# A change to a kernel

A Trainium2 kernel in raw Bass. Each change is traced through the code before it is run; then its result is given, and at the end why.

## The inputs

From the reference program:

~~~python
D_MODEL = 2048
BATCH = 1
SEQ = 512
DEPTH = 1
CHUNK = 64
D_MIX = D_MODEL
ATTN_WIDTH = D_MIX // 2
SSD_WIDTH = D_MIX - ATTN_WIDTH
ATTN_HEAD_DIM = 128
ATTN_Q_HEADS = ATTN_WIDTH // ATTN_HEAD_DIM
ATTN_KV_HEADS = 2
ROPE_THETA = 500000.0
ROPE_PARTIAL_DIV = 4
IDX_HEADS = 16
IDX_HEAD_DIM = 64
IDX_TOPK_MAX = 256
Q_BLOCK = 128
SSD_HEAD_DIM = 64
SSD_HEADS = SSD_WIDTH // SSD_HEAD_DIM
SSD_GROUPS = 4
SSD_HEADS_PER_GROUP = SSD_HEADS // SSD_GROUPS
SSD_STATE = 128
SSD_CONV = 4
SSD_CHUNK = CHUNK
SSD_XBC_WIDTH = SSD_WIDTH + 2 * SSD_GROUPS * SSD_STATE
DEEPNORM_ALPHA = (2.0 * DEPTH) ** 0.25
DEEPNORM_BETA = (8.0 * DEPTH) ** -0.25
LN_EPS = 1e-5
RMS_EPS = 1e-5
IN_WIDTHS = (
    ATTN_Q_HEADS * ATTN_HEAD_DIM,
    ATTN_KV_HEADS * ATTN_HEAD_DIM,
    ATTN_KV_HEADS * ATTN_HEAD_DIM,
    ATTN_WIDTH,
    IDX_HEADS * IDX_HEAD_DIM,
    IDX_HEAD_DIM,
    IDX_HEADS,
    SSD_WIDTH,
    SSD_XBC_WIDTH,
    SSD_HEADS,
)
IN_TOTAL = sum(IN_WIDTHS)
VALUE_COL = 2
def setup_inputs(seed=0):
    out = dict(first_inputs(seed))
    for name, value in second_inputs(seed + 1).items():
        if name != "x":
            out[name + "_2"] = value
    return out
def setup_inputs(seed=0):
    import zlib
    import numpy as np
    out = dict(_drawn_inputs(seed))
    spreads = {}
    factors = {'conv_b': 7.585,
     'ln_b': 3.834,
     'norm1_g_2': 5.291,
     'gm_norm_g_2': 8.0,
     'gm_bs_2': 4.269,
     'q_norm_g_2': 8.0,
     'k_norm_g_2': 8.0,
     'out_norm_g_2': 6.091,
     'norm2_g_2': 4.954,
     'b_group_2': 8.0,
     'b_route_2': 8.0}
    for name, (base, spread) in spreads.items():
        noise = np.random.default_rng([zlib.crc32(name.encode()), seed]).standard_normal(out[name].shape)
        drawn = base * np.exp(spread * noise) if base else spread * noise
        out[name] = __import__('jax').numpy.asarray(drawn.astype(out[name].dtype))
    for name, factor in factors.items():
        out[name] = (out[name] * factor).astype(out[name].dtype)
    return out
~~~

## The kernel

This version passes the check below. Parts that the changes do not touch are left out, as marked.

~~~python
import concourse.bass as bass
from concourse import mybir
from contextlib import ExitStack
import numpy as np
F32 = mybir.dt.float32
I32 = mybir.dt.int32
ALU = mybir.AluOpType
ACT = mybir.ActivationFunctionType
AX = mybir.AxisListType
P = 128
S = 512
D = 2048
TT = S // P
KD = D // P
BLK = 64
NE, NG, EPG, DE = 32, 4, 8, 256
NOVER = 16
KEPT, TWINS = 3, 2
TWIN_AT = (10, 18)
NST = NE + TWINS
NCOL = NST + NOVER + 2
# ... lines 22 to 40 left out
TURN_OF.update({n: n for n in range(NST, NCOL)})
def host_constants():
# ... lines 43 to 53 left out
    parts = {
        "ident": (p == f),
# ... lines 56 to 66 left out
        "pick_no": (tok[:, None, :] + np.array([1.0, 1.0 + S])[None, :, None]).reshape(P, 2 * TT),
        "half_off": p // BLK - 2.0,
        "row_no": p,
        "nowhere": 4.0 * S * 8 + 2.0 * p,
# ... lines 71 to 73 left out
        "turn_no": np.broadcast_to(np.array([TURN_OF[c] for c in range(NCOL)], np.float32)[None, :], (P, NCOL)),
# ... lines 75 to 86 left out
    def do(self, ins, sem=None, value=None):
        if sem is None:
            self.n += 1
            ins.then_inc(self.own, 1)
            self.last = (self.own, self.n)
        else:
            if value is None:
                value = self.counts[sem.name] = self.counts.get(sem.name, 0) + 1
            ins.then_inc(sem, 1)
            self.last = (sem, value)
    def settle(self):
        self.eng.wait_ge(*self.last)
def program(nc, a, out):
    ctx = ExitStack()
    with ctx:
        def sb(name, shape, dt=F32):
            return ctx.enter_context(nc.sbuf_tensor(name, shape, dt))
        sems = {}
        def sem(name):
            if name not in sems:
                sems[name] = ctx.enter_context(nc.semaphore(name))
            return sems[name]
# ... lines 109 to 112 left out
        RA = sb("RA", [P, 10240])
        RG = sb("RG", [P, 6144])
        cst = sb("cst", [P, CONST.shape[1]])
        C = {k: cst[:, i:j] for k, (i, j) in COLS.items()}
        ident = C["ident"]
        ps = [ctx.enter_context(nc.psum_tensor(f"bank{i}", [P, 512], F32)) for i in range(8)]
# ... lines 119 to 153 left out
        kiT = sb("kiT", [P, S])[:, :]
# ... lines 155 to 180 left out
        def tri(part, j):
            return part[:, off[j]:off[j] + S - P * j]
        hsq = RA[:, 5376:5888].rearrange("p (t e) -> p t e", t=TT)
        gate = RG[:, 4096:6144]
        gate2 = RA[:, 7680:8704]
        gtmp = RA[:, 2048:2560]
        homes = [RX[:, 0:4096], RX[:, 4096:8192], RG[:, 0:4096], RW[:, 0:4096], RW[:, 4096:8192], RM[:, 0:4096], RM[:, 4096:8192], RH[:, 0:4096], RH[:, 4096:8192]]
        pieces = [x[:, 2048 * s:2048 * s + 2048] for x in homes for s in range(2)]
        GATE0, UP0, GATE1, UP1, DOWN0, DOWN1 = range(6)
        def half_in(n):
            return pieces[n % PIECES].rearrange("p (j n) -> p j n", j=8)
        def half_out(n):
            return pieces[n % PIECES]
        xg = [RA[:, b:b + 1024] for b in (2048, 3072, 8704)]
        xgx = [x.rearrange("p (q j) -> p j q", j=8) for x in xg]
        xgT = [RG[:, 4096 + 1024 * u:4096 + 1024 * (u + 1)].rearrange("p (j h s) -> p j h s", j=8, h=2) for u in range(2)]
        yb = [RA[:, 1024 * u:1024 * u + 1024] for u in range(2)]
        xmul = RA[:, 4096:5120].rearrange("p (j h s) -> p j h s", j=8, h=2)
        GUs = [RA[:, 5632 + 256 * u:5888 + 256 * u] for u in range(2)]
        SGt = [RA[:, 5120 + 128 * u:5248 + 128 * u].rearrange("p (m s) -> p m s", m=2) for u in range(2)]
        hb = [RA[:, 5376 + 128 * u:5504 + 128 * u].rearrange("p (m s) -> p m s", m=2) for u in range(2)]
        Hh = RH[:, :].rearrange("p (t h q j) -> p t h j q", t=TT, h=2, j=8)
# ... lines 203 to 208 stand in the diff
        flat = SM[:, :, :].rearrange("p t e -> p (t e)")
        t1, Gm = flat[:, 0:256], flat[:, 256:384]
        dtb = sb("dtb", [P, 16])
        alog = sb("alog", [P, 16])
        dsk = sb("dsk", [P, 16])
        packrow = sb("packrow", [108, P])
        pack = sb("pack", [P, 108])
        dtx = RA[:, 9984:10048].rearrange("p (t h) -> p t h", t=TT)
        dmx = RA[:, 10048:10112].rearrange("p (t h) -> p t h", t=TT)
        dna = RA[:, 10112:10176].rearrange("p (t h) -> p t h", t=TT)
        dt_ = sb("dt_", [P, TT, 16])
        dtA = sb("dtA", [P, TT, 16])
        ea = alog
        nacum = sb("nacum", [P, TT, 16])
        tot = sb("tot", [P, TT, 16])
        dec = sb("dec", [P, TT, 16])
        eac = sb("eac", [P, TT, 16])
        cdec = sb("cdec", [P, TT, 16])
        ss = sb("ss", [P, 32])
# ... lines 228 to 236 left out
        MV = sb("MV", [P, 6, KD])
# ... lines 238 to 263 left out
        e2v = sb("e2v", [P, TT])
        E1 = RA[:, 6512:6640].rearrange("p (t e) -> p t e", t=TT)
        E2 = RA[:, 6640:6768].rearrange("p (t e) -> p t e", t=TT)
        EM = RA[:, 6768:6896].rearrange("p (t e) -> p t e", t=TT)
        E12 = RA[:, 6512:6768].rearrange("p (k t e) -> p k t e", k=2, t=TT)
        prod = RA[:, 7200:7456].rearrange("p (k t e) -> p k t e", k=2, t=TT)
        cnt = RA[:, 7456:7680].rearrange("p (e n) -> p e n", n=7)
        passed = RA[:, 6144:6200].rearrange("p (m n) -> p m n", n=7)
        over_of = RA[0:1, 6400:6400 + NOVER * NE].rearrange("p (b e) -> p b e", e=NE)
        spent = [x[:, :, :].rearrange("p t h -> p (t h)") for x in (dt_, dtA, nacum, tot)]
        nbk, bend = spent[2][:, 0:NE], spent[2][:, NE:2 * NE]
        rank_, full64, slot, blk = (spent[3][:, 8 * n:8 * n + 8] for n in range(4))
        twin, dyn, upto_e, held = (RA[:, b:b + NE] for b in (7344, 7376, 7408, 7200))
        later = spent[3][:, 32:64]
        per_e = RA[:, 7232:7328].rearrange("p (v e) -> p v e", v=3)
        dots = RG[:, 4096:4864].rearrange("p (v m e) -> p v m e", v=3, e=NE)
        E8 = RA[:, 6512:6768].rearrange("p (m e) -> p m e", e=NE)
        dot = RA[:, 7200:7224].rearrange("p (v m) -> p v m", v=3)
        perm_of, permf = RA[:, 6512:6544], RA[:, 6544:6545]
        permi = sb("permi", [P, 1], I32)
# ... lines 284 to 290 stand in the diff
        first_rs = cdec[:, 0, 0:KEPT]
        found = RA[:, 7456:7456 + 3 * NCOL].rearrange("p (v b) -> p v b", v=3)
        slot_w, slot_rs = found[:, 1], found[:, 2]
        turn_of, is_later, pick_dest = (RA[:, 7620 + 8 * n:7628 + 8 * n] for n in range(3))
        OSB = RA[:, 0:1024].rearrange("p (m s) -> p m s", m=8)
        wab = sb("wab", [P, 2 * TT])
        blke = RA[0:1, 6912:6912 + NOVER]
        blki = sb("blki", [1, NOVER], I32)
        nbi = sb("nbi", [1, 1], I32)
        IDX = [sb(f"IDX{u}", [P, 1], I32) for u in range(2)]
        ODX = [sb(f"ODX{u}", [P, 2], I32) for u in range(2)]
        WDX = [sb(f"WDX{u}", [P, 2]) for u in range(2)]
        SDX = [sb(f"SDX{u}", [P, 1]) for u in range(2)]
        rows_d = nc.dram_tensor("rows_d", (TT * 16, P), F32, kind="Internal").ap()
        gates_d = nc.dram_tensor("gates_d", (2, D), F32, kind="Internal").ap()
        res_d = nc.dram_tensor("res_d", (S, D), F32, kind="Internal").ap()
        go_d = nc.dram_tensor("go_d", (P, 3, NOVER + 2), I32, kind="Internal").ap()
        slot_d = nc.dram_tensor("slot_d", (P, 3, NOVER + 2), F32, kind="Internal").ap()
        w_in, w_out, w_in2, w_out2 = a["w_in"][0], a["w_out"][0], a["w_in_2"][0], a["w_out_2"][0]
# ... lines 310 to 343 left out
        landed = [0, 0, 0, 0]
        slots_in_turn = [0, 1, 2, 3]
        for c, ch in enumerate(chunks):
            for q in loading(c, slots_in_turn[len(loads):len(loads) + len(quarters(c))]):
                s = slots_in_turn[len(loads)]
                landed[s] += 32 if ch[0] in ("small", "out2") else 16
                load_of[c, q] = (s, landed[s])
# ... lines 351 to 360 left out
        def left(c, name):
            if c in FAST_TAIL:
                if name[0] == "S":
# ... lines 364 to 367 left out
            if name[0] == "S":
# ... lines 369 to 447 left out
        def plan_inside(c):
            for kt in range(KD):
# ... lines 450 to 505 left out
                if t in LOGITS_AT:
                    for r in range(2):
                        plan(("S", LOGITS_AT[t], r), 4 + r)
# ... lines 509 to 549 left out
        def filled(eng, key):
            b, n = use[key]
            eng.wait_ge(bank_full[b], n + 1)
            return ps[b]
# ... lines 554 to 567 left out
        def column(n):
            return BLOCKS[n][1] if n < NST else n
# ... lines 570 to 573 left out
        landed_dense = [0] * 14 + landed
# ... lines 575 to 580 left out
        def _(sp):
# ... lines 582 to 605 left out
            ident_cols = slice(*COLS["ident"])
            sp.dma_start(ident, a["const"][:, ident_cols]).then_inc(sem("ident_landed"), 16)
# ... lines 608 to 673 left out
            for w in range(2):
                sp.wait_ge(sem(f"xg_landed{w}"), 16)
# ... lines 676 to 696 left out
            with sp.Fori(0, NOVER // 4) as i:
                with sp.If(i * 4 < over):
                    for w in range(4):
# ... lines 700 to 702 left out
                        sp.wait_ge(sem("half_up"), i * 4 + (NST + OVER_FREED[w]))
                        sp.dma_start(pieces[at[GATE0]], wgv[0][e]).then_inc(piece_landed[at[GATE0]], 16)
                        sp.dma_start(pieces[at[UP0]], wuv[0][e]).then_inc(piece_landed[at[UP0]], 16)
                        sp.wait_ge(sem("up_done"), i * 4 + (NST + OVER_FREED[w]))
                        sp.dma_start(pieces[at[GATE1]], wgv[1][e]).then_inc(piece_landed[at[GATE1]], 16)
                        sp.dma_start(pieces[at[UP1]], wuv[1][e]).then_inc(piece_landed[at[UP1]], 16)
                        sp.wait_ge(sem("down_done"), i * 4 + (NST + OVER_FREED[w]))
# ... lines 710 to 712 left out
        def _(pool):
# ... lines 714 to 752 left out
            def gather(w, index):
                pool.indirect_dma_start(out=xg[w], out_offset=None, in_=res_rows, in_offset=bass.IndirectOffsetOnAxis(ap=index, axis=0),
                                        bounds_check=2 * S - 1, oob_is_err=False).then_inc(sem(f"xg_landed{w}"), 16)
            def write(w, index):
                pool.indirect_dma_start(out=out_rows, out_offset=bass.IndirectOffsetOnAxis(ap=index, axis=0), in_=yb[w], in_offset=None,
                                        bounds_check=2 * S - 1, oob_is_err=False).then_inc(sem(f"y_added{w}"), 16)
            def add(w, index):
                pool.indirect_dma_start(out=out_rows, out_offset=bass.IndirectOffsetOnAxis(ap=index, axis=0), in_=yb[w], in_offset=None,
                                        bounds_check=2 * S - 1, oob_is_err=False, compute_op=ALU.add).then_inc(sem(f"y_added{w}"), 16)
# ... lines 762 to 768 left out
            for b in range(NST):
# ... lines 770 to 776 left out
                write(b % 2, first_gi[:, column(b):column(b) + 1])
                if b + 3 < NST + 2:
                    gather(b % 3, gi[:, column(b + 3):column(b + 3) + 1])
                if b:
                    pool.wait_ge(sem(f"y_added{1 - b % 2}"), 32 * ((b + 1) // 2))
                add(b % 2, later_gi[:, column(b):column(b) + 1])
                if b == 1:
                    for n, table in enumerate((gi, first_gi, later_gi)):
                        pool.dma_start(go_d[:, n, :], table[:, NST:NCOL]).then_inc(sem("over_stored"), 16)
                    for n, table in enumerate((slot_w, held_back, slot_rs)):
                        pool.dma_start(slot_d[:, n, :], table[:, NST:NCOL]).then_inc(sem("over_stored"), 16)
            with pool.Fori(0, NOVER // 4) as i:
                with pool.If(i * 4 < over):
                    for w in range(4):
# ... lines 791 to 795 left out
                        pool.dma_start(SDX[u][:, :], slot_d[:, 2, bass.ds(i * 4 + (w + 2), 1)], allow_slow_non_contiguous=True).then_inc(sem(f"wd_landed{u}"), 16)
                        pool.wait_ge(sem("y_taken"), i * 4 + (NST + 1 + w))
# ... lines 798 to 800 left out
                        pool.wait_ge(sem(f"y_added{1 - u}"), i * 64 + (16 * NST + 32 * ((w + 1) // 2)))
# ... lines 802 to 805 left out
        def _(pe):
            def claim(key):
# ... lines 808 to 810 left out
                return ps[b]
# ... lines 812 to 815 left out
            def transposes(key, srcs):
                bk = claim(key)
                for n, src in enumerate(srcs):
                    ins = nc.tensor.transpose(bk[0:src.shape[1], n * P:n * P + src.shape[0]], src, ident[0:src.shape[0], 0:src.shape[0]])
# ... lines 820 to 839 left out
            def logits(u):
# ... lines 841 to 845 left out
                for r in range(2):
                    key = ("S", u, r)
# ... lines 848 to 861 left out
            def zbank(h, j):
                bk = ps[use["Z", h, (0, 1, 2, 1)[j]][0]]
                return bk[:, 384:512] if j == 3 else bk[:, 0:S - P * j]
            def scores(h):
# ... lines 866 to 871 left out
                for j in (0, 1, 3, 2):
                    ins = nc.tensor.matmul(zbank(h, j), kT2[:, h, j * P:(j + 1) * P], qT2[:, h, j * P:S], start=j != 3, stop=True, skip_group_check=True)
                    if j != 1:
                        full(ins, ("Z", h, (0, 1, 2, 1)[j]))
            def log_a(h):
                pe.wait_ge(sem("fail_ready"), h + 1)
                for j in (0, 1, 3, 2):
                    bk = zbank(h, j)
                    n = S - P * j
                    for jj in range(j, 4):
                        nc.tensor.matmul(bk[:, (jj - j) * P:n], C["neg_from"] if jj == j else C["neg_ones"], tri(SPall, jj),
                                         start=False, stop=False, skip_group_check=True)
                    ins = nc.tensor.matmul(bk[:, 0:P], ident, C["not_before"], start=False, stop=True, skip_group_check=True)
# ... lines 885 to 1027 left out
            def project_seven(c):
                token_major = chunks[c][5]
                kt = 0
                for n, (name, factor, q, _) in enumerate(SEVEN):
# ... lines 1032 to 1034 left out
                    if factor[0] == "S":
# ... lines 1036 to 1042 left out
                    for k in range(half):
                        for j in range(2):
                            part, tile = slice(256 * j, 256 * j + 256), slice(j * P, j * P + P)
                            x, y = (a[:, k, tile], b[:, k, :]) if token_major else (b[:, k, tile], a[:, k, :])
                            ins = nc.tensor.matmul(bk[:, part], x, y, start=name not in ("M2", "M3") and k + j == 0, stop=k == half - 1, skip_group_check=True)
# ... lines 1048 to 1057 left out
            def project_tiles(c, between):
                act = {"out": M, "out2": yT}.get(chunks[c][0], X)
                kk = chunks[c][4]
                for j in range(4):
# ... lines 1062 to 1065 left out
                    for q in quarters(c):
# ... lines 1067 to 1070 left out
                        for k in range(8):
                            kt = 8 * h + k
                            ka = (kt + 8) % KD if c == LAST_OUT else kt
                            ins = nc.tensor.matmul(bk[:, 256 * n:256 * n + 256], act[:, ka, j * P:(j + 1) * P], quarter(c, q)[:, k, :],
                                                   start=q == (0, 0) and k == 0, stop=kt == kk - 1, skip_group_check=True)
# ... lines 1076 to 1095 left out
            def route_first():
                bk = claim("LT")
                pe.wait_ge(sem("router_folded"), 1)
                for k in range(8):
                    pe.wait_ge(*freed(("hR", k)))
                    lo = 64 * (k % 2)
                    ins = nc.tensor.matmul(bk[lo:lo + 36, :], WR[:, k, :], XP[:, k, :], start=k < 2, stop=False, skip_group_check=True)
                ins.then_inc(sem("first_routed"), 1)
            def route_rows(tt):
                bk = ps[use["LT"][0]]
                for q in range(2):
                    pe.wait_ge(*freed(("hS", tt, q)))
                for j in range(8):
                    lo = 64 * (j % 2)
                    ins = nc.tensor.matmul(bk[lo:lo + 36, tt * P:(tt + 1) * P], WR[:, 8 + j, :], XS[tt % 2][:, j, :], start=False, stop=tt == 3 and j >= 6,
                                           skip_group_check=True)
# ... lines 1112 to 1190 left out
            for x in range(2):
                bk = claim(("LTT", x))
                rows = slice(64 * x, 64 * x + 36)
                for tt in range(TT):
                    ins = nc.tensor.transpose(bk[:, tt * 36:(tt + 1) * 36], LTs[rows, tt * P:(tt + 1) * P], ident[rows, rows])
                full(ins, ("LTT", x))
            bk = claim("rank")
            pe.wait_ge(sem("choice_ready"), 1)
            nc.tensor.matmul(bk[:, 0:P], C["before"], EM.rearrange("p t e -> p (t e)"), start=True, stop=False, skip_group_check=True)
            for s in range(TT):
                ins = nc.tensor.matmul(bk[:, (s + 1) * NE:P + NE].rearrange("p (t e) -> p t e", e=NE), C["ones"],
                                       EM[:, s, :].unsqueeze(1).to_broadcast([P, TT - s, NE]), start=False, stop=s == TT - 1, skip_group_check=True)
            full(ins, "rank")
            bk = claim("slots0")
            pe.wait_ge(sem("first_onehots"), 1)
            for m in range(8):
                ins = nc.tensor.matmul(bk[:, 0:2 * KEPT], OS[:, m, :], BV0[:, m].rearrange("p v b -> p (v b)"), start=m == 0, stop=m == 7)
            full(ins, "slots0")
            pe.wait_ge(sem("first_tables"), 1)
            def slots():
                bk = claim("slots")
                pe.wait_ge(sem("onehots_ready"), 1)
                for back, spots in ((0, OS), (3 * NCOL, OSB)):
                    for m in range(8):
# ... lines 1215 to 1226 stand in the diff
                    for lo, w in ((0, wg), (64, wu)):
                        ins = nc.tensor.matmul(ps[2][lo:lo + 64, 0:256], xgT[u][:, j, h, :], w[:, j, :], start=h + j == 0, stop=h + j == 8)
                ins.then_inc(sem("up_done" if h else "half_up"), 1)
            def turn_gu(u):
                for m in range(2):
                    ins = nc.tensor.transpose(ps[3][:, m * P:(m + 1) * P], GUs[u][:, m * P:(m + 1) * P], ident)
                ins.then_inc(sem("gu_turned"), 1)
            def down(u, m, wd):
                for n in range(2):
                    for half in range(2):
                        ins = nc.tensor.matmul(ps[4 + n][64 * half:64 * half + 64, :], hb[u][:, m, :],
                                               wd[:, 1024 * half + n * 512:1024 * half + (n + 1) * 512], start=m == 0, stop=m == 1)
# ... lines 1239 to 1245 stand in the diff
                    over = pe.value_load(nbi[0:1, 0:1], min_val=0, max_val=NOVER - 1)
                u, pos = b % 2, BLOCKS[b][0]
                pe.wait_ge(sem("xt_ready"), b + 1)
                if b:
                    pe.wait_ge(sem("gu_copied"), b)
                for h in range(2):
                    landed(6 * pos + 2 * h)
                    landed(6 * pos + 2 * h + 1)
                    gate_up(u, h, half_in(6 * pos + 2 * h), half_in(6 * pos + 2 * h + 1))
                if b == 0:
                    slots()
                pe.wait_ge(sem("gu_copied"), b + 1)
# ... lines 1258 to 1264 stand in the diff
                for m in range(2):
                    landed(6 * pos + DOWN0 + m)
                    down(u, m, half_out(6 * pos + DOWN0 + m))
            with pe.Fori(0, NOVER // 4) as i:
                with pe.If(i * 4 < over):
                    for w in range(4):
                        u = w % 2
                        at = OVER_PIECES[w]
                        pe.wait_ge(sem("xt_ready"), i * 4 + (NST + w + 1))
                        pe.wait_ge(sem("gu_copied"), i * 4 + (NST + w))
                        for h in range(2):
                            for n in (at[2 * h], at[2 * h + 1]):
                                pe.wait_ge(piece_landed[n], i * (32 if n >= 12 else 16) + (landed_dense[n] + 16 * (in_static[n] + (2 if w == 3 else 1))))
                            gate_up(u, h, half_in(at[2 * h]), half_in(at[2 * h + 1]))
# ... lines 1279 to 1285 stand in the diff
                            n = at[DOWN0 + m]
                            pe.wait_ge(piece_landed[n], i * (32 if n >= 12 else 16) + (landed_dense[n] + 16 * (in_static[n] + (2 if w == 3 else 1))))
                            down(u, m, half_out(n))
        @block.scalar
        def _(act):
            st = Steps(act, sem("act_done"))
            def fn(dst, src, func, s=None, v=None, **kw):
                st.do(nc.scalar.activation(dst, src, func, **kw), s, v)
            act.dma_start(H[:, :, 0:512], x_rows[:, :, 0:512]).then_inc(sem("ident_landed"), 16)
            for kt in range(1, KD, 2):
                bk = filled(act, ("xT", kt))
                fn(X[:, kt, :], bk[:, :], ACT.Copy, *freed(("xT", kt)))
                if kt == 1:
                    act.wait_ge(sem("ident_landed"), 48)
                    fn(csil[:, :], ccol[:, :], ACT.Silu, sem("csil_ready"))
            def pair(bk):
                return bk[:, :].rearrange("p (t n) -> p t n", t=2)
            def take_product(c, name, dst, func, done=None):
                key = ("P", c, name)
                src = pair(filled(act, key))
# ... lines 1306 to 1315 left out
            def take_post(c):
                kind = chunks[c][0]
                i = c - first[kind]
                for key in posts(c):
# ... lines 1320 to 1329 left out
                    elif kind == "q2":
                        fn(qT2[:, j, :], bk[:, :], ACT.Copy, *freed(key), scale=pack[:, 102:103])
                    elif kind == "k2":
                        fn(kT2[:, j, :], bk[:, :], ACT.Copy, *freed(key), scale=pack[:, 97:98])
            def work(c):
# ... lines 1335 to 1384 left out
                if kind in ("q2", "k2"):
                    act.wait_ge(sem("mean_ready"), ("q2", "k2").index(kind) + 1)
                    fn(rs[:, 0:16], rs[:, 0:16], ACT.Sqrt, sem("root_ready"))
# ... lines 1388 to 1404 left out
            def last_rows():
# ... lines 1406 to 1419 left out
                for u in range(2):
                    fn(xg[u], C["ones"][:, 0:1].to_broadcast([P, 1024]), ACT.Copy, sem("xg_zero"), scale=0.0)
# ... lines 1422 to 1458 left out
                        act.wait_ge(*(freed(("P", c - 1, "M4")) if FAST_OUT.index(c) else (sem("attended"), 8)))
# ... lines 1460 to 1495 left out
            def ssd_first():
                act.wait_ge(sem("cum_ready"), 1)
                fn(eac[:, :, :], nacum[:, :, :], ACT.Exp, scale=-1.0)
                fn(cdec[:, :, :], tot[:, :, :], ACT.Exp)
                fn(dec[:, :, :], dec[:, :, :], ACT.Exp, sem("cum_exp"))
            def ssd_rows():
                fn(packrow[0:64, :], filled(act, "rows")[0:64, 0:P], ACT.Copy, *freed("rows"), scale=-1.0)
# ... lines 1503 to 1514 left out
            def take_gated():
                for ct in range(8):
                    fn(M[:, 8 + ct, :], filled(act, ("ZT", ct))[:, :], ACT.Copy, *freed(("ZT", ct)), scale=pack[:, 80 + ct:81 + ct])
# ... lines 1518 to 1546 left out
            def weigh(h):
                if h:
                    filled(act, ("O", h - 1))
                for j, made in ((0, 1), (1, 3), (3, 3), (2, 4)):
                    act.wait_ge(sem("log_a_ready"), 4 * h + made)
                    bk = ps[use["Z", h, (0, 1, 2, 1)[j]][0]]
                    src = bk[:, 384:512] if j == 3 else bk[:, 0:S - P * j]
# ... lines 1554 to 1559 left out
            def take_head(h):
                key = ("yT", h)
                ct = (h + 4) % 8
                fn(yT[:, h, :], filled(act, key)[:, :], ACT.Copy, *freed(key), scale=pack[:, 88 + ct:89 + ct])
            def va_root():
                act.wait_ge(sem("mean_ready"), 3)
                fn(rs[:, 0:16], rs[:, 0:16], ACT.Sqrt, sem("root_ready"))
# ... lines 1567 to 1570 left out
            def gated2():
                act.wait_ge(sem("mean_ready"), 4)
                fn(rs[:, 0:16], rs[:, 0:16], ACT.Sqrt, sem("root_ready"))
# ... lines 1574 to 1667 left out
            def standard_row(tt):
# ... lines 1669 to 1671 left out
                fn(H[:, tt, :], H[:, tt, :], ACT.Identity, sem("standard_row"), scale=rs[:, tt:tt + 1], bias=mv[:, tt, 0:1])
# ... lines 1673 to 1678 left out
            def normal_row(tt):
# ... lines 1680 to 1682 left out
                fn(XR[tt], H[:, tt, :], ACT.Copy, sem("xn_tile"), scale=ss[:, 8 + tt:9 + tt])
            def take_hidden(tt):
                for q in (2, 3):
                    key = ("hT", tt, q)
                    bk = filled(act, key)
                    for k in range(4):
                        kt = 4 * q + k
                        fn(X[:, kt, tt * P:(tt + 1) * P], bk[:, k * P:(k + 1) * P], ACT.Identity, *(freed(key) if k == 3 else (None, None)),
                           scale=G1[:, kt:kt + 1], bias=MV[:, 0, kt:kt + 1])
# ... lines 1692 to 1707 left out
            def copy_gu(u):
                nc.scalar.activation(GUs[u], ps[2][:, 0:256], ACT.Copy).then_inc(sem("gu_copied"), 1)
            def silu_gate(u):
                nc.scalar.activation(SGt[u], ps[3][:, 0:256].rearrange("p (m x s) -> p m x s", m=2, x=2)[:, :, 0, :], ACT.Silu).then_inc(sem("silu_gate"), 1)
            for b in range(NST):
# ... lines 1713 to 1719 left out
            with act.Fori(0, NOVER // 4) as i:
                with act.If(i * 4 < over):
                    for w in range(4):
                        u = w % 2
                        act.wait_ge(sem("up_done"), i * 4 + (NST + w + 1))
                        copy_gu(u)
                        act.wait_ge(sem("gu_turned"), i * 4 + (NST + w + 1))
                        silu_gate(u)
            fours = (over + 3) // 4
            for u in range(2):
                act.wait_ge(sem(f"y_added{u}"), fours * 64 + 16 * NST)
                act.wait_ge(sem(f"xg_landed{1 + u}"), fours * 32 + 16 * 12)
            act.sem_inc(sem("scattered"), 1)
        @block.vector
        def _(dve):
            v = nc.vector
            st = Steps(dve, sem("dve_done"))
            def tt_(dst, x, y, op, s=None, n=None):
                st.do(v.tensor_tensor(dst, x, y, op), s, n)
            def ts(dst, x, s1, s2, op0, op1=None, s=None, n=None):
                if op1 is None:
                    st.do(v.tensor_scalar(dst, x, s1, None, op0), s, n)
                else:
                    st.do(v.tensor_scalar(dst, x, s1, s2, op0, op1), s, n)
# ... lines 1744 to 1748 left out
            def mod_steps(n):
                for _ in range(n):
# ... lines 1751 to 1753 left out
                    if kt == 0:
                        if s:
                            filled(dve, ("mod", vec - 1))
                        ts(macc, mring[:, s % 2, :], csil[:, kt:kt + 1], None, ALU.mult, s=mod_used)
# ... lines 1758 to 1764 left out
            def mod_take(vec):
                key = ("mod", vec)
                bk = filled(dve, key)
                if vec in (3, 4):
                    shape = "p (h b j) -> p h b j"
                    own = per(C["own32"].unsqueeze(1).to_broadcast([P, 2, 32]), [P, 2, 32, 8])
                    modm = macc[:, 0:S].rearrange(shape, h=2, j=8)
# ... lines 1772 to 1774 left out
                else:
                    modm = macc[:, 0:S].rearrange("p (b k) -> p b k", k=KD)
# ... lines 1777 to 1784 left out
            def time_steps():
                tt_(dtx[:, :, :], SM[:, :, 80:96], dtb[:, :].unsqueeze(1).to_broadcast([P, TT, 16]), ALU.add)
                st.settle()
                ts(dmx[:, :, :], dtx[:, :, :], 0.0, None, ALU.max)
# ... lines 1789 to 1793 left out
            def take_sums():
                bk = filled(dve, "cum")
                ts(nacum[:, :, :].rearrange("p t h -> p (t h)"), bk[:, 0:64], -1.0, None, ALU.mult)
# ... lines 1797 to 1799 left out
            def index_sums(part):
                for m in part:
# ... lines 1802 to 1808 left out
                    if hd == 0:
                        ts(BIAS[i], r, w, None, ALU.mult, s=sem("relu_used"))
# ... lines 1811 to 1814 left out
            def choose(round_):
# ... lines 1816 to 1818 left out
                if round_ == 0:
                    ts(BIAS[0], C["late_chunk"], NEG, None, ALU.mult)
# ... lines 1821 to 1834 left out
            def shift_row(tt):
                st.do(v.bn_aggr(mv[:, tt, :], bst[:, tt, :, :].rearrange("p c s -> p (c s)")))
                st.settle()
                ts(rs[:, tt:tt + 1], mv[:, tt, 1:2], 1e-5, None, ALU.add)
                st.settle()
                st.do(v.reciprocal(rs[:, tt:tt + 1], rs[:, tt:tt + 1]), sem("var_ready"))
# ... lines 1841 to 1851 left out
            def take_hidden(tt):
                for q in (0, 1):
                    key = ("hT", tt, q)
                    bk = filled(dve, key)
                    for k in range(4):
                        kt = 4 * q + k
                        ts(X[:, kt, tt * P:(tt + 1) * P], bk[:, k * P:(k + 1) * P], G1[:, kt:kt + 1], MV[:, 0, kt:kt + 1], ALU.mult, ALU.add,
# ... lines 1859 to 2036 left out
            ts(pack[:, 102:103], pack[:, 96:97], float(DH) ** -0.5, None, ALU.mult)
# ... lines 2038 to 2051 left out
            def inv_mean(dst, src, n, eps, s):
                ts(dst, src, 1.0 / n, eps, ALU.mult, ALU.add)
                st.settle()
                st.do(v.reciprocal(dst, dst), s)
            def work(c):
                kind = chunks[c][0]
                i = c - first[kind]
                if kind == "xbc":
                    for j in range(4):
# ... lines 2061 to 2071 left out
                        ts(y, bk[:, :], pack[:, 48 + e:49 + e], pack[:, 64 + e:65 + e], ALU.mult, ALU.add)
                        for k in (1, 2, 3):
                            st.settle()
                            stt(y[:, k:S], bk[:, 0:S - k], pack[:, 16 * (3 - k) + e:16 * (3 - k) + e + 1], y[:, k:S], ALU.mult, ALU.add)
                        st.settle()
                        dve.sem_inc(sem("conv_done"), 1)
                elif kind == "small":
# ... lines 2079 to 2082 left out
                    ts(wi[:, :, :], SM[:, :, 64:80], 1.0 / 32, None, ALU.mult)
# ... lines 2084 to 2098 left out
                elif kind in ("q2", "k2"):
# ... lines 2100 to 2105 left out
                    dve.wait_ge(sem("root_ready"), n + 1)
# ... lines 2107 to 2209 left out
            def logits(u):
# ... lines 2211 to 2215 left out
                for r in range(2):
                    key = ("S", u, r)
                    bk = filled(dve, key)
                    st.do(v.tensor_tensor_reduce(out=Pb[u % 2][:, r, 0:nk], in0=bk[:, 0:nk], in1=BIAS[i], scale=float(DH) ** -0.5,
                                                 scalar=-3e38, op0=ALU.add, op1=ALU.max, accum_out=mx[:, u % 2, r:r + 1]), *freed(key))
                st.settle()
                ts(nm[:, u % 2, 0:2], mx[:, u % 2, 0:2], -1.0, None, ALU.mult, s=sem("max_ready"))
            def normalise(u):
                nk = (HALVES[u][1] + 1) * P
                dve.wait_ge(sem("exp_done"), u + 1)
                st.do(v.reciprocal(rc[:, u % 2, 0:2], sm[:, u % 2, 0:2]))
# ... lines 2227 to 2250 left out
            def zbank(h, j):
                bk = filled(dve, ("Z", h, (0, 1, 2, 1)[j]))
                return bk[:, 384:512] if j == 3 else bk[:, 0:S - P * j]
            def negative_abs(h):
                if h:
                    dve.wait_ge(sem("log_a_ready"), 4 * h)
                for j in (0, 1, 3, 2):
                    ts(tri(SPall, j), zbank(h, j), 0.0, None, ALU.max)
# ... lines 2259 to 2294 left out
            def va_scale():
                dve.wait_ge(sem("root_ready"), 3)
# ... lines 2297 to 2300 left out
            def gate_spatial():
# ... lines 2302 to 2317 left out
                dve.wait_ge(sem("root_ready"), 4)
# ... lines 2319 to 2461 left out
            st.do(v.reciprocal(pg[:, :], pg[:, :]))
# ... lines 2463 to 2483 left out
            ts(later, C["block_no"][:, 0:NE], KEPT - 0.5, None, ALU.is_gt)
# ... lines 2485 to 2489 left out
            ranks = bk[:, 0:P].rearrange("p (t e) -> p t e", t=TT)
            st.settle()
            tt_(prod, E12, ranks.unsqueeze(1).to_broadcast([P, 2, TT, NE]), ALU.mult)
            st.settle()
            st.do(v.tensor_reduce(rank_[:, :].rearrange("p (k t) -> p k t", k=2), prod, AX.X, ALU.add))
            st.settle()
            spots = OS.rearrange("p m (h s) -> p m h s", h=2)
            spot_no = C["block_no"].unsqueeze(1).unsqueeze(1).to_broadcast([P, 8, 2, BLK])
            tt_(spots, rank_[:, :].unsqueeze(2).unsqueeze(2).to_broadcast([P, 8, 2, BLK]), spot_no, ALU.is_equal, sem("first_onehots"))
            tt_(cnt, per(bk[:, P:P + NE], [P, NE, 7]), C["thresholds"][:, 1:8].unsqueeze(1).to_broadcast([P, NE, 7]), ALU.is_gt, *freed("rank"))
            dve.wait_ge(*freed("rank"))
            st.settle()
            st.do(v.tensor_reduce(nbk[:, :], cnt, AX.X, ALU.add))
            def index_columns(found, lo, hi, out):
                cols = slice(lo, hi)
                ts(fsc[:, cols], found, 0.0, C["nowhere"], ALU.is_equal, ALU.mult)
                ts(fgo[:, cols], found, S + 0.5, -2.0 * S, ALU.is_gt, ALU.mult)
                st.settle()
                stt(fsc[:, cols], found, 2.0, fsc[:, cols], ALU.mult, ALU.add)
# ... lines 2509 to 2520 stand in the diff
            st.do(v.tensor_tensor_scan(upto_e, C["ones"][:, 0:NE], twin, 0.0, ALU.mult, ALU.add))
            st.do(v.tensor_reduce(full64[:, :], passed, AX.X, ALU.add))
            st.settle()
            stt(twin, upto_e, TWINS + 0.5, twin, ALU.is_le, ALU.mult)
            stt(slot[:, :], full64[:, :], -float(BLK), rank_[:, :], ALU.mult, ALU.add)
            st.settle()
            tt_(dyn, nbk, twin, ALU.subtract)
            ts(upto_e, upto_e, float(TWINS), None, ALU.min)
            st.settle()
            st.do(v.tensor_tensor_scan(bend, C["ones"][:, 0:NE], dyn, 0.0, ALU.mult, ALU.add))
            ts(held, upto_e, upto_e[:, NE - 1:NE], -1.0, ALU.subtract, ALU.mult)
            st.settle()
            tt_(held, held, later, ALU.mult)
            tt_(dyn, bend, dyn, ALU.subtract)
            st.settle()
            tt_(held, held, C["block_no"][:, 0:NE], ALU.add)
            stt(nbk, upto_e, -2.0, dyn, ALU.add, ALU.subtract)
            st.settle()
            stt(per_e[:, 0], upto_e, KEPT - 1.0, held, ALU.add, ALU.subtract)
# ... lines 2540 to 2542 left out
            stt(dyn, dyn, NST - 1.0, twin, ALU.add, ALU.subtract)
# ... lines 2544 to 2556 left out
            def by_chunk(x):
                return x.rearrange("p (h j) -> p j h", h=2)
            def take_turned(w, taken):
                for n in range(2):
                    part = slice(4 * n, 4 * n + 4)
                    ins = v.tensor_tensor(xmul[:, part], ps[n][:, :].rearrange("p (j h s) -> p j h s", j=4, h=2),
                                          per(by_chunk(G2[:, :])[:, part], [P, 4, 2, BLK]), ALU.mult)
                ins.then_inc(sem("t_taken"), 1)
                dve.wait_ge(sem("t_taken"), taken)
                v.tensor_tensor(xgT[w], xmul, per(by_chunk(MV[:, 3, :]), [P, 8, 2, BLK]), ALU.add).then_inc(sem("xt_ready"), 1)
            def hidden(u):
                v.tensor_tensor(hb[u], SGt[u], ps[3][:, 0:256].rearrange("p (m x s) -> p m x s", m=2, x=2)[:, :, 1, :],
                                ALU.mult).then_inc(sem("h_ready"), 1)
            def take_y(u, w, weight, held, parts):
                for n in range(2):
                    part = slice(n * 512, (n + 1) * 512)
                    v.scalar_tensor_tensor(out=yb[u][:, part], in0=ps[4 + n][:, :], scalar=weight, in1=gate2[:, part],
                                           op0=ALU.mult, op1=ALU.mult).then_inc(sem("y_parts"), 1)
                for n in range(2):
                    part = slice(n * 512, (n + 1) * 512)
# ... lines 2577 to 2587 stand in the diff
            tt_(dot[:, 1], dot[:, 1], full64[:, :], ALU.add)
            st.settle()
            tt_(blk[:, :], blk[:, :], dot[:, 1], ALU.add)
            st.settle()
            stt(blk[:, :], full64[:, :], 1.0, blk[:, :], ALU.min, ALU.mult)
            st.settle()
            tt_(blk[:, :], blk[:, :], dot[:, 0], ALU.add)
            st.settle()
            dve.wait_ge(sem("xt_ready"), 1)
            eq, dest, root = BVW[:, :, 1], BVW[:, :, 0], BVW[:, :, 2]
            tt_(eq, per(blk[:, :], [P, 8, NCOL]), C["block_no"][:, 0:NCOL].unsqueeze(1).to_broadcast([P, 8, NCOL]), ALU.is_equal)
            dve.wait_ge(sem("gates_exp"), 2)
            wa, wb = wab[:, 0:TT], wab[:, TT:2 * TT]
            ts(wa, e2v[:, :], 1.0, None, ALU.add)
            st.settle()
            st.do(v.reciprocal(wa, wa))
            st.settle()
            tt_(wa, wa, pg[:, :], ALU.mult)
            tt_(dest, eq, C["turn_no"].unsqueeze(1).to_broadcast([P, 8, NCOL]), ALU.mult)
            tt_(root.rearrange("p (k t) b -> p k t b", k=2), eq.rearrange("p (k t) b -> p k t b", k=2), rs8.unsqueeze(3).to_broadcast([P, 2, TT, NCOL]), ALU.mult)
# ... lines 2608 to 2612 left out
            tt_(is_later[:, TT:2 * TT], turn_of[:, 0:TT], turn_of[:, TT:2 * TT], ALU.is_lt)
            st.settle()
            stt(pick_dest.rearrange("p (k t) -> p k t", k=2), is_later.rearrange("p (k t) -> p k t", k=2), float(S),
                C["pick_no"][:, 0:TT].unsqueeze(1).to_broadcast([P, 2, TT]), ALU.mult, ALU.add)
            st.settle()
            tt_(dest, eq, per(pick_dest, [P, 8, NCOL]), ALU.mult)
            st.settle()
            tt_(eq, eq, per(wab[:, :], [P, 8, NCOL]), ALU.mult)
# ... lines 2621 to 2630 left out
            def overflow():
                tt_(over_of, bend[0:1, :].unsqueeze(1).to_broadcast([1, NOVER, NE]), per(C["block_no"][0:1, 0:NOVER], [1, NOVER, NE]), ALU.is_le)
                st.settle()
                st.do(v.tensor_reduce(blke[:, :], over_of, AX.X, ALU.add))
                st.settle()
                ts(blke[:, :], blke[:, :], NE - 1.0, None, ALU.min)
                st.settle()
                st.do(v.tensor_copy(blki[:, :], blke[:, :]))
                st.do(v.tensor_copy(nbi[:, :], bend[0:1, NE - 1:NE]))
                st.settle()
                dve.sem_inc(sem("over_known"), 1)
            bk = filled(dve, "slots")
            both = bk[:, 0:6 * NCOL].rearrange("p (o v b) -> p o v b", o=2, v=3)
            st.do(v.tensor_copy(found, both[:, 0]))
            st.settle()
            st.do(v.tensor_copy(found[:, :, KEPT:NCOL:2], both[:, 1, :, KEPT:NCOL:2]), *freed("slots"))
            dve.wait_ge(*freed("slots"))
            def tables():
                index_columns(found[:, 0], 0, NCOL, fsc)
# ... lines 2650 to 2665 stand in the diff
                u = b % 2
                if b == OVER_READ:
                    over = dve.value_load(nbi[0:1, 0:1], min_val=0, max_val=NOVER - 1)
                if b == 3:
                    overflow()
                dve.wait_ge(sem("silu_gate"), b + 1)
                hidden(u)
                dve.wait_ge(sem("t_done"), b + 2)
                if b:
                    dve.wait_ge(sem("up_done"), b)
# ... lines 2676 to 2682 stand in the diff
                at = slice(column(b), column(b) + 1)
                take_y(u, b % 3, slot_w[:, at], held_back[:, at], 2 * b)
            with dve.Fori(0, NOVER // 4) as i:
                with dve.If(i * 4 < over):
                    for w in range(4):
                        u = w % 2
                        dve.wait_ge(sem("silu_gate"), i * 4 + (NST + w + 1))
                        hidden(u)
                        dve.wait_ge(sem("t_done"), i * 4 + (NST + w + 2))
                        dve.wait_ge(sem("up_done"), i * 4 + (NST + w))
                        take_turned(1 - u, i * 4 + (NST + w + 2))
                        dve.wait_ge(sem("down_done"), i * 4 + (NST + w + 1))
# ... lines 2695 to 2701 stand in the diff
        "w_gate_2", "w_up_2", "w_down_2"]
def kernel(**inputs):
    import concourse.bacc as bacc
    from concourse.bass_utils import run_bass_kernel_spmd as run
    nc = bacc.Bacc("TRN2", target_bir_lowering=False, num_devices=1)
    arrays, args = {}, {}
    for name in _INS:
        arr = np.ascontiguousarray(inputs[name])
        arrays[f"in_{name}"] = arr
        args[name] = nc.dram_tensor(f"in_{name}", arr.shape, mybir.dt.from_np(arr.dtype), kind="ExternalInput").ap()
    arrays["in_const"] = CONST
    args["const"] = nc.dram_tensor("in_const", CONST.shape, F32, kind="ExternalInput").ap()
    out = nc.dram_tensor("out_0", (1, S, D), F32, kind="ExternalOutput").ap()
    program(nc, args, out)
    r = run(nc, [arrays], core_ids=[0])
    return r.results[0]["out_0"]
~~~

## The check

Each version is built for the chip and then run in the instruction-level simulator with its race detector on. The run must end, and the outputs must be finite and agree with the reference within bounds. A version can fail by a data race, a semaphore race, a deadlock, NaN or inf, wrong values, a read of memory that it has not written, or a refusal by the build. The simulator fills memory that was never written with NaN and refuses most reads of bytes that still belong to an earlier tile. The race detector takes semaphore waits and drains, with what follows from them, as order. Queue order serves between TensorE's matmuls and transposes, except in the row-tile case below; on another engine it does not order a compute instruction's write after an earlier compute instruction's read, whatever the distance. It also counts as data races, when nothing orders them, two engines on one PSUM bank and 32-partition quadrant, reads included; two matmuls from different row tiles of one tiling mode into one bank and quadrant; and two Pool instructions in which different Q7 cores both read or both write the same 16 partitions, the cores being counted from each operand's start partition. A wait on an engine's compute instruction covers its earlier compute instructions. Most reads of SBUF or PSUM bytes last written under another tensor's name are refused, padding included.

## Change 1, to the kernel above

~~~diff
--- before.py
+++ after.py
@@ -203,6 +203,7 @@
         XP = RM[:, 4096:8192].rearrange("p (k t) -> p k t", k=8)
         XS = [RA[:, b:b + 1024].rearrange("p (j t) -> p j t", j=8) for b in (6144, 8704)]
         LTs = RA[:, 9728:10240]
+        root_diag = [RA[:, 9728 + 128 * u:9856 + 128 * u] for u in range(2)]
         OS = RA[:, 8704:9728].rearrange("p (m s) -> p m s", m=8)
         BVW = RA[:, 4096:4096 + 24 * NCOL].rearrange("p (m v b) -> p m v b", m=8, v=3)
         SM = sb("SM", [P, TT, 96])
@@ -284,7 +285,7 @@
         BV0 = RA[:, 10144:10144 + 16 * KEPT].rearrange("p (m v b) -> p m v b", m=8, v=2)
         fsc = RA[:, 6200:6200 + NCOL]
         fgo = RA[:, 6260:6260 + NCOL]
-        not_later, is_first = RA[:, 6320:6320 + NCOL], RA[:, 6144:6144 + NCOL]
+        not_later = RA[:, 6320:6320 + NCOL]
         gi = spent[0][:, 0:NCOL].bitcast(I32)
         first_gi, later_gi = (x[:, :, :].rearrange("p t h -> p (t h)")[:, 0:NCOL].bitcast(I32) for x in (dtA, dec))
         held_back = eac[:, :, :].rearrange("p t h -> p (t h)")[:, 0:NCOL]
@@ -1215,12 +1216,13 @@
                         ins = nc.tensor.matmul(bk[:, back:back + 3 * NCOL], spots[:, m, :], BVW[:, m].rearrange("p v b -> p (v b)"),
                                                start=m == 0, stop=m == 7, skip_group_check=True)
                 full(ins, "slots")
-            def turn(w, scaled, taken):
-                pe.wait_ge(sem("xg_scaled"), scaled)
+            def turn(w, landed, u, rooted, taken):
+                pe.wait_ge(sem(f"xg_landed{w}"), landed)
+                pe.wait_ge(sem("rooted"), rooted)
                 if taken is not None:
                     pe.wait_ge(sem("t_taken"), taken)
                 for j in range(8):
-                    ins = nc.tensor.transpose(ps[j // 4][:, (j % 4) * P:(j % 4 + 1) * P], xgx[w][:, j, :], ident)
+                    ins = nc.tensor.matmul(ps[j // 4][:, (j % 4) * P:(j % 4 + 1) * P], xgx[w][:, j, :], root_diag[u], start=True, stop=True, skip_group_check=True)
                 ins.then_inc(sem("t_done"), 1)
             def gate_up(u, h, wg, wu):
                 for j in range(8):
@@ -1239,7 +1241,7 @@
                 ins.then_inc(sem("down_done" if m else "half_down"), 1)
             def landed(n):
                 pe.wait_ge(piece_landed[n % PIECES], landed_dense[n % PIECES] + 16 * (n // PIECES + 1))
-            turn(0, 1, None)
+            turn(0, 16, 0, 1, None)
             for b in range(NST):
                 if b == OVER_READ:
                     pe.wait_ge(sem("over_known"), 1)
@@ -1258,7 +1260,7 @@
                 if b:
                     pe.wait_ge(sem("h_ready"), b)
                 turn_gu(u)
-                turn((b + 1) % 3, b + 2, b + 1)
+                turn((b + 1) % 3, 16 * ((b + 1) // 3 + 1), 1 - u, b + 2, b + 1)
                 pe.wait_ge(sem("h_ready"), b + 1)
                 if b:
                     pe.wait_ge(sem("y_taken"), b)
@@ -1279,7 +1281,7 @@
                         pe.wait_ge(sem("gu_copied"), i * 4 + (NST + w + 1))
                         pe.wait_ge(sem("h_ready"), i * 4 + (NST + w))
                         turn_gu(u)
-                        turn(2 - u, i * 4 + (NST + w + 2), i * 4 + (NST + w + 1))
+                        turn(2 - u, i * 32 + 16 * (12 + (w + 1) // 2), 1 - u, i * 4 + (NST + w + 2), i * 4 + (NST + w + 1))
                         pe.wait_ge(sem("h_ready"), i * 4 + (NST + w + 1))
                         pe.wait_ge(sem("y_taken"), i * 4 + (NST + w))
                         for m in range(2):
@@ -2509,12 +2511,15 @@
                 st.settle()
                 stt(out, fsc[:, cols], C["half_off"], fgo[:, cols], ALU.add, ALU.add)
                 st.settle()
+            def root_on_diagonal(u, root):
+                ts(root_diag[u], ident, root, None, ALU.mult, s=sem("rooted"))
             bk = filled(dve, "slots0")
             index_columns(bk[:, 0:KEPT], 0, KEPT, gi[:, 0:KEPT])
             dve.sem_inc(sem("first_tables"), 1)
             st.do(v.tensor_copy(first_rs, bk[:, KEPT:2 * KEPT]), *freed("slots0"))
             dve.wait_ge(*freed("slots0"))
-            st.settle()
+            for u in range(2):
+                root_on_diagonal(u, first_rs[:, u:u + 1])
             tt_(passed, per(rank_[:, :], [P, 8, 7]), C["thresholds"][:, 1:8].unsqueeze(1).to_broadcast([P, 8, 7]), ALU.is_ge)
             stt(twin, nbk, 1.0, later, ALU.min, ALU.mult)
             st.settle()
@@ -2577,11 +2582,6 @@
                     dve.wait_ge(sem("y_parts"), parts + n + 1)
                     ins = v.scalar_tensor_tensor(out=yb[u][:, part], in0=xg[w][:, part], scalar=held, in1=yb[u][:, part], op0=ALU.mult, op1=ALU.add)
                 ins.then_inc(sem("y_taken"), 1)
-            def scale(w, landed, by):
-                dve.wait_ge(sem(f"xg_landed{w}"), landed)
-                v.tensor_scalar(xg[w], xg[w], by, None, ALU.mult).then_inc(sem("xg_scaled"), 1)
-            scale(0, 16, first_rs[:, 0:1])
-            scale(1, 16, first_rs[:, 1:2])
             dve.wait_ge(sem("t_done"), 1)
             take_turned(0, 1)
             stt(blk[:, :], full64[:, :], 1.0, dot[:, 2], ALU.is_equal, ALU.mult)
@@ -2650,16 +2650,12 @@
                 st.do(v.tensor_copy(gi[:, KEPT:NCOL], fsc[:, KEPT:NCOL]))
                 st.settle()
                 dve.sem_inc(sem("tables_ready"), 1)
-                ts(held_back, slot_rs, 1e-20, None, ALU.max)
                 ts(fgo, found[:, 0], S + 0.5, 16.0 * S, ALU.is_gt, ALU.mult)
                 ts(not_later, found[:, 0], S + 0.5, 16.0 * S, ALU.is_lt, ALU.mult)
-                ts(is_first, found[:, 0], S + 0.5, None, ALU.is_lt)
-                st.settle()
-                st.do(v.reciprocal(held_back, held_back))
+                ts(held_back, found[:, 0], S + 0.5, None, ALU.is_lt)
+                st.settle()
                 tt_(first_gi, fsc, fgo, ALU.add)
                 tt_(later_gi, fsc, not_later, ALU.add)
-                st.settle()
-                tt_(held_back, held_back, is_first, ALU.mult)
                 st.settle()
                 dve.sem_inc(sem("tables_ready"), 1)
             for b in range(NST):
@@ -2676,7 +2672,7 @@
                 take_turned(1 - u, b + 2)
                 if b == 0:
                     tables()
-                scale((b + 2) % 3, 16 * ((b + 2) // 3 + 1), first_rs[:, 2:3] if b == 0 else slot_rs[:, column(b + 2):column(b + 2) + 1])
+                root_on_diagonal(u, first_rs[:, 2:3] if b == 0 else slot_rs[:, column(b + 2):column(b + 2) + 1])
                 dve.wait_ge(sem("down_done"), b + 1)
                 if b >= 2:
                     dve.wait_ge(sem(f"y_added{u}"), 32 * (b // 2))
@@ -2695,7 +2691,7 @@
                         dve.wait_ge(sem(f"y_added{u}"), i * 64 + (16 * NST + 32 * (w // 2)))
                         dve.wait_ge(sem(f"wd_landed{u}"), i * 96 + 48 * (w // 2 + 1))
                         take_y(u, 1 + u, WDX[u][:, 0:1], WDX[u][:, 1:2], i * 8 + (2 * NST + 2 * w))
-                        scale(1 + u, i * 32 + (16 * 12 + 16 * (w // 2 + 1)), SDX[u][:, 0:1])
+                        root_on_diagonal(u, SDX[u][:, 0:1])
 _INS = ["x", "w_in", "w_out", "conv_w", "conv_b", "dt_bias", "a_log", "d_skip", "ssd_norm_w", "ln_g", "ln_b", "c_2",
         "w_mod_2", "b_mod_2", "mod_layer_2", "norm1_g_2", "w_in_2", "gm_norm_g_2", "gm_ws_2", "gm_bs_2", "q_norm_g_2",
         "k_norm_g_2", "out_norm_g_2", "w_out_2", "norm2_g_2", "w_group_2", "b_group_2", "w_route_2", "b_route_2",
~~~

### Trace

1. The hunks in order.
 - `root_diag`: two [P,128] views at RA 9728:9856 and 9856:9984, over the head of `LTs`.
 - `is_first` (RA 6144) is dropped; `not_later` stays.
 - `turn` gets waits on `xg_landed{w}` and a new semaphore `rooted`, and its transposes become matmuls into ps[0] and ps[1].
 - The three `turn` calls get new counts.
 - `root_on_diagonal` is added, and a settle after the `first_rs` copy is replaced by two calls of it.
 - `scale` and its `xg_scaled` increments go, so `xg` stays unscaled.
 - `held_back` becomes a 0/1 table.
 - The static and overflow loops on Vector call `root_on_diagonal` in place of `scale`.

2. Arithmetic. The matmul gives `lhsT.T @ rhs`, so out[q, s] = sum over p of xg[p, 8q+j] * diag[p, s] = xg[s, 8q+j] * root[s]. The old path scaled row s and then transposed it, which is the same value and layout. In `take_y` the old term was (xg*rs) * (is_first/rs); the new one is xg * is_first. These agree. The separate root multiply inside `take_turned` was never there, so nothing is applied twice.

3. Does the sum over partitions spread garbage from rows the gather skipped? Out-of-bounds indices leave old bytes, and 0 * NaN would now reach every column, whereas the transpose only moved it to one. `xg[0]` and `xg[1]` are filled by the ACT copies with `scale=0.0` (`xg_zero`). `xg[2]` is RA 8704:9728, exactly the range of `OS`, all of it written with 0/1 by `tt_(spots, ...)`. Later trips leave finite residual rows. Empty slots have root 0 from the one-hot matmul, so their terms are 0. For an empty slot found is 0, so the held factor is 1 on stale finite data, and its destination is a `nowhere` index, dropped by `oob_is_err=False`. No NaN arises here.

4. PSUM. Four matmuls share a bank, each `start=True, stop=True`, in disjoint 128-column parts. The Trainium skill's PSUM page says that first_mm clears bits, not data, and that packed groups are fine when nothing accumulates. Each is complete alone. 128 fp32 columns fit, both operands are fp32 in SBUF over 128 partitions, and the output is PSUM. The stride of 8 in `xgx` is a free-dimension step. Legal.

5. `root_diag` bytes. `LTs` is read by the "LTT" transposes, which precede "slots0" on TensorE. Vector writes `root_diag` after `filled(dve, "slots0")`, and that wait covers the earlier TensorE reads. Neighbours: `OS`, `XS[1]` and `xg[2]` end at 9728; `dtx` starts at 9984; `BV0` starts at 10144. No printed name overlaps 9728:9984 after that point; definitions in the omitted lines cannot be examined.

6. Removed settle. Its target was the `first_rs` copy, on `freed("slots0")`. The line just before, `dve.wait_ge(*freed("slots0"))`, waits for the same increment, so `root_on_diagonal` reads landed bytes. The next writes, `passed` and `twin`, follow the same wait for all older reads, and the new instructions read only `ident` and `first_rs`. `first_rs` lies in `cdec`, which is not reused by `spent`, `held_back` (eac) or `later_gi` (dec).

7. `rooted` counts. Two increments come before the loop (blocks 0 and 1); trip b adds block b+2's root.
 - First turn: waits 1, diag 0.
 - b=0: turn of block 1 waits 2, diag 1.
 - b=1: block 2 waits 3, diag 0, written at Vector b=0 with u=0.
 - b=16: block 17 waits 18, diag 1, written at Vector b=15 with u=1.
 - b=33: block 34 waits 35, diag 0, written at b=32.
 - Overflow w=0, i=0: block 35 waits NST+2=36, diag 1, written at b=33. w=1 waits 37, from Vector's w=0; w=3 waits 39. The next i adds 4.
 All match.

8. Can Vector overwrite a diagonal still being read? In trip b it writes `root_diag[b%2]`, last read by the turn of block b, which makes `t_done` b+1. Vector has already waited `t_done >= b+2`. In overflow it waits NST+w+2+4i before writing diag u. The line `dve.wait_ge(sem("t_done"), b + 2)` closes it.

9. `xg_landed` counts. Static gathers run over blocks 0..35, 12 per buffer.
 - Block 0: 16. Block 1: 16. Block 2: 16. Block 3: buffer 0, 32.
 - Block 34: buffer 1, 16*(34//3+1)=192, the twelfth gather.
 - Overflow: block 35, buffer 2, 192; block 36, buffer 1, 208; block 37, buffer 2, 208; block 38, buffer 1, 224; i=1, w=0, block 39, buffer 2, 224 = 14 gathers (12, then 37 and 39).
 All are exact. Could two gathers to one buffer be in flight at a wait? The next gather into a buffer reuses bytes `take_y` reads, and its `y_taken` follows `down_done`, later on TensorE than this wait. The static Pool lines that hold that wait are not printed; the requirement existed before too.

10. Vector lost its own wait on `xg_landed`. `take_y` for block b reads `xg[b%3]`; Vector has waited `t_done` of that block, and TensorE waited for the landing before it. The chain gives the order. A gather into that buffer after `y_taken` also covers TensorE's new read, since Vector waited `down_done` b+1 before `take_y`, and the turn precedes it.

11. Is turn(0) too early for ps[0] and ps[1]? It formerly waited for a `scale` placed after more Vector work. The printed Vector lines between the "slots0" release and the old place (`passed`, `twin`, scans) read SBUF. The "rank" bank was waited free before, and "slots0" before `rooted`. Part of 2540-2556 is omitted. No printed reader remains.

12. `SDX`. `root_on_diagonal(u, SDX[u])` follows the `wd_landed` wait. Pool rewrites SDX[u] two trips later; in the trip between it waits `y_taken` NST+1+w, an instruction of Vector after the root read. A wait covers earlier instructions, so this closes.

13. `Steps.last` now becomes (`rooted`, n) after each root. The next `settle` in `overflow()` follows its own `tt_`, and no settle stands in the Fori body. The parameter `landed` of `turn` shadows the helper only inside `turn`.

14. `tables()`. `found` was settled before, `held_back` is written once, and the settle before the second `tables_ready` covers it. Both increments remain. The write to `fgo` follows the settle that ends `index_columns`.

15. Deadlock. TensorE's turn of block b+1 needs a root from Vector trip b-1 and a gather released by `y_taken` b-1. Neither depends on TensorE work later than down of block b-2, or than turn b for the root. No cycle. No printed line waits on `xg_scaled` any more; omitted lines cannot be checked for one.

16. Weighing. No fault was found. The riskiest access is Vector's rewrite of `root_diag[u]` against TensorE's read, closed by the `t_done >= b+2` wait. Next is the earlier turn(0) on banks 0 and 1, whose omitted neighbours leave some doubt. The version is expected to pass.

Verdict before the run: it passes the check (chance of passing: 86 in 100).

### Result

The version passed the check. It also gave the right result on a Trainium2 chip.

## Why change 1 passed

A near version failed with a data race:

~~~text
RaceCondition: Single-core race (core 0)
READ(RA) without proper synchronization with prior op WRITE(RA) which is DVE instruction #1256, but this READ is only synchronized with DVE instructions through #1254.
Prior Instruction I-13437 : DVE TensorScalarPtr wait:S[bank_free5]>=80 out=[dt.float32@RA_set+9728:[[10240, 128], [1, 128]]] in=[dt.float32@cst_set:[[1651, 128], [1, 128]], dt.float32@cdec_set:[[64, 128], [1, 1]]] op0=AluOpType.mult reverse0=False op1=AluOpType.bypass reverse1=False apply_transpose=False is_tensor_scalar_addr=False is_scalar_tensor_tensor=False is_tensor_tensor_scan=False negate_second_output=False  update:S[root_ready]++1
[cut]
~~~

From that version to this one:

~~~diff
--- before.py
+++ after.py
@@ -1219,5 +1219,5 @@
             def turn(w, landed, u, rooted, taken):
                 pe.wait_ge(sem(f"xg_landed{w}"), landed)
-                pe.wait_ge(sem("root_ready"), rooted)
+                pe.wait_ge(sem("rooted"), rooted)
                 if taken is not None:
                     pe.wait_ge(sem("t_taken"), taken)
@@ -2513,5 +2513,5 @@
                 st.settle()
             def root_on_diagonal(u, root):
-                ts(root_diag[u], ident, root, None, ALU.mult, s=sem("root_ready"))
+                ts(root_diag[u], ident, root, None, ALU.mult, s=sem("rooted"))
             bk = filled(dve, "slots0")
             index_columns(bk[:, 0:KEPT], 0, KEPT, gi[:, 0:KEPT])
~~~

`turn` now reads a diagonal that Vector has to write first, and the printed order between the two is `pe.wait_ge(sem("rooted"), rooted)` against `s=sem("rooted")`. In the printed code only `root_on_diagonal` increments that name, so count 1 means diagonal 0 is written, 2 means diagonal 1, and block n waits for n+1.

The near version used `root_ready` on both sides. That name already belongs to Scalar: the q2/k2 branch, `va_root` and `gated2` each end a Sqrt with `sem("root_ready")`, and Vector waits on it up to 4. `sem(name)` returns the same semaphore for the same name. The first `turn` asked only for 1, so Scalar's earlier increments already met the wait.

The message names the unprotected write: `TensorScalarPtr` to `RA_set+9728`, with `cst_set` and `cdec_set` inputs and `update:S[root_ready]++1`. That is `root_diag[0]` made from `first_rs[:, 0:1]`. The reader is cut off; likely it is the first `turn` matmul, synchronized only through #1254 while the write is #1256.

The deciding rule comes from the code and the message: a wait proves a write only if no increments other than the write's own, or ones ordered after the write, can meet its count. The near version on a chip: not run.

The trace in hindsight. The forecast was right. Step 7 decided it: it matches each `rooted` count to a write, and recounting blocks 0, 2, 17, 34 and 35 and overflow trips 1 and 3 gives the same numbers and diagonals. Step 1 calls the semaphore new, but no step compares the name with `root_ready`, whose older increments broke the near version. Step 16 ranked the rewrite against the earlier read highest, whereas the near failure was a read against the first write of diagonal 0. Steps 5, 9, 11 and 15 left doubts on left-out lines; the pass settles for the simulator that no race, stale waiter or deadlock arose there, and the chip run gave the right result.

To carry over. When a change adds a producer and a consumer tied by a counting semaphore that starts at 1, check that no other engine already increments that name, since earlier increments meet the wait before the new write.
